# A change to a kernel

A Trainium2 kernel in Tile for eight cores. Each change is traced through the code before it is run; then its result is given, and at the end why.

## The inputs

From the reference program:

~~~python
D_MODEL = 2048
BATCH = 1
SEQ = 512
DEPTH = 1
MEM_LEN = 256
HEAD_DIM = 128
MOBA_HEADS = 8
MOBA_BLOCK = 256
MOBA_TOPK = 3
MOBA_Q_CHUNK = 16
DIL_CONFIGS = ((128, 1), (512, 4), (2048, 16))
DIL_HEADS_PER_GROUP = 4
MEM_HEADS = 4
MEM_HEAD_DIM = 256
ROPE_THETA = 10000.0
RMS_EPS = 1e-6
NEG = -1e30
N_BRANCH = 3
W_A = MOBA_HEADS * HEAD_DIM
W_B_QKV = len(DIL_CONFIGS) * DIL_HEADS_PER_GROUP * HEAD_DIM
W_B_OUT = DIL_HEADS_PER_GROUP * HEAD_DIM
W_M = MEM_HEADS * MEM_HEAD_DIM
IN_SPLITS = (W_A, W_A, W_A, W_A, W_B_QKV, W_B_QKV, W_B_QKV, W_B_OUT, W_M, W_M, N_BRANCH * D_MODEL)
IN_WIDTH = sum(IN_SPLITS)
kernel_name = "hybrid_moba_dilated_memory_gated"
_drawn_inputs = setup_float32
def setup_float32(seed: int = 0) -> dict:
    key = jax.random.key(0)
    ks = jax.random.split(key, 11)
    f32 = jnp.float32
    x = jax.random.normal(ks[0], (BATCH, SEQ, D_MODEL), f32)
    mem = jax.random.normal(ks[1], (BATCH, MEM_LEN, D_MODEL), f32)
    norm_in_g = 1.0 + 0.05 * jax.random.normal(ks[2], (DEPTH, D_MODEL), f32)
    norm_mem_g = 1.0 + 0.05 * jax.random.normal(ks[3], (D_MODEL,), f32)
    w_in = jax.random.normal(ks[4], (DEPTH, D_MODEL, IN_WIDTH), f32) * D_MODEL ** -0.5
    w_mem_kv = jax.random.normal(ks[5], (DEPTH, D_MODEL, 2 * W_M), f32) * D_MODEL ** -0.5
    w_proj_a = jax.random.normal(ks[6], (DEPTH, W_A, D_MODEL), f32) * W_A ** -0.5
    w_proj_b = jax.random.normal(ks[7], (DEPTH, W_B_OUT, D_MODEL), f32) * W_B_OUT ** -0.5
    w_proj_m = jax.random.normal(ks[8], (DEPTH, W_M, D_MODEL), f32) * W_M ** -0.5
    w_out = jax.random.normal(ks[9], (DEPTH, D_MODEL, D_MODEL), f32) * D_MODEL ** -0.5
    norm_final_g = 1.0 + 0.05 * jax.random.normal(ks[10], (D_MODEL,), f32)
    return {"x": x, "mem": mem, "norm_in_g": norm_in_g, "norm_mem_g": norm_mem_g,
            "w_in": w_in, "w_mem_kv": w_mem_kv, "w_proj_a": w_proj_a, "w_proj_b": w_proj_b,
            "w_proj_m": w_proj_m, "w_out": w_out, "norm_final_g": norm_final_g}
def setup_float32(seed=0):
    import zlib
    import numpy as np
    out = dict(_drawn_inputs(seed))
    spreads = {}
    factors = {'norm_in_g': 7.58, 'norm_mem_g': 8.0}
    for name, (base, spread) in spreads.items():
        noise = np.random.default_rng([zlib.crc32(name.encode()), seed]).standard_normal(out[name].shape)
        drawn = base * np.exp(spread * noise) if base else spread * noise
        out[name] = __import__('jax').numpy.asarray(drawn.astype(out[name].dtype))
    for name, factor in factors.items():
        out[name] = (out[name] * factor).astype(out[name].dtype)
    return out
def setup_inputs():
    return {k: jnp.asarray(v).astype(jnp.bfloat16) for k, v in setup_float32(0).items()}
~~~

## The kernel

This version passes the check below.

~~~python
import numpy as np
import ml_dtypes
from concourse import bass, mybir
BF, F16, F32 = mybir.dt.bfloat16, mybir.dt.float16, mybir.dt.float32
AF = mybir.ActivationFunctionType
OP = mybir.AluOpType
AX = mybir.AxisListType
ALL8 = ("core_a", "core_b", "hbm")
P = 128
NK = 16
D = 2048
EPS = 1e-6
NEG = -1e30
QA, KA, VA, ZA, QB, KB, VB, ZB, QM, ZM, GT = (
    0, 1024, 2048, 3072, 4096, 5632, 7168, 8704, 9216, 10240, 11264)
def input_shard_spec():
    return {
        "w_proj_a": (None, None, ALL8),
        "w_proj_b": (None, None, ALL8),
        "w_proj_m": (None, None, ALL8),
        "w_out": (None, None, ALL8),
        "w_mem_kv": (None, None, ALL8),
        "norm_final_g": (ALL8,),
    }
def _tables():
    pos = np.arange(512)
    seq = 2 * (pos % 256) + pos // 256
    half = 64
    inv = (np.float32(10000.0) ** (-np.arange(half, dtype=np.float32) / np.float32(half))).astype(np.float32)
    ang = (seq.astype(np.float32)[:, None] * inv[None, :]).astype(np.float32)
    cos = np.cos(ang).astype(np.float32).T
    sin = np.sin(ang).astype(np.float32).T
    rope = np.concatenate([np.concatenate([cos, cos], 0), np.concatenate([sin, sin], 0)], 1)
    perm = np.zeros((P, P), np.float32)
    for m in range(64):
        perm[m + 64, m] = -1.0
        perm[m, m + 64] = 1.0
    ident = np.eye(P, dtype=np.float32)
    s_q = seq.reshape(4, P)
    mask_a = np.zeros((P, 4, 512), np.float32)
    for qt in range(4):
        mask_a[:, qt, :] = np.where(seq[None, :] <= s_q[qt][:, None], 0.0, NEG)
    mask_b = np.zeros((2, P, 1536), np.float32)
    for par in range(2):
        own = 2 * np.arange(256) + par
        for t in range(2):
            sq = own[t * P:(t + 1) * P][:, None]
            allk = seq if t else np.concatenate([seq[0:128], seq[256:384]])
            ownk = own[: (t + 1) * P]
            parts = []
            for keys, win, dil in ((allk, 128, 1), (ownk, 512, 4), (ownk, 2048, 16)):
                dl = sq - keys[None, :]
                parts.append(np.where((dl >= 0) & (dl % dil == 0) & (dl <= win), 0.0, NEG))
            full = np.concatenate(parts, 1)
            if t == 0:
                mask_b[par, :, 0:512] = full
            else:
                mask_b[par, :, 512:1536] = full
    bf = ml_dtypes.bfloat16
    return (rope.astype(np.float16), perm.astype(np.float16), ident,
            mask_a.reshape(P, 2048).astype(bf), mask_b.reshape(2 * P, 1536).astype(bf))
def kernel(tc, ins, outs):
    nc = tc.nc
    out = outs[0][0]
    x, mem, w = ins["x"][0], ins["mem"][0], ins["w_in"][0]
    rope_np, perm_np, ident_np, mask_a_np, mask_b_np = _tables()
    rope_d = nc.inline_tensor(rope_np, name="rope_tab")
    perm_d = nc.inline_tensor(perm_np, name="perm_tab")
    ma_d = nc.inline_tensor(mask_a_np, name="mask_a_tab")
    mb_d = nc.inline_tensor(mask_b_np, name="mask_b_tab")
    pid = nc.sync.partition_id()
    vpid = nc.vector.partition_id()
    vpar, vpair = vpid % 2, vpid // 2
    par = pid % 2
    pair = pid // 2
    c128 = lambda base: bass.ds(base + pid * P, P)
    h128 = lambda base: bass.ds(base + pair * P, P)
    groups = [list(range(8))]
    RW = 272
    with (
        tc.sbuf_pool(name="one", bufs=1) as one,
        tc.sbuf_pool(name="wp", bufs=8) as wpool,
        tc.sbuf_pool(name="wk", bufs=2) as wk,
        tc.psum_pool(name="ps", bufs=1) as ps,
    ):
        def acc(n=512):
            return ps.tile([P, n], F32, name="acc", tag="acc", bufs=6)
        def tp(shape, dt):
            return ps.tile(shape, dt, name="tp", tag="tp", bufs=2)
        gmat = one.tile([32, P], BF, name="gmat")
        nc.scalar.dma_start(out=gmat[0:16, :], in_=ins["norm_in_g"][0].rearrange("(k p) -> k p", p=P))
        nc.scalar.dma_start(out=gmat[16:32, :], in_=ins["norm_mem_g"][:].rearrange("(k p) -> k p", p=P))
        xs = one.tile([P, 4, D], BF, name="xs", tag="xs")
        wg = one.tile([P, NK, 2, 256], BF, name="wg", tag="wg")
        xv = x.rearrange("(ih p two) d -> p two ih d", two=2, p=P)
        wv = w.rearrange("(k p) c -> p k c", p=P)
        def load_x(pr, k0, k1):
            nc.sync.dma_start(out=xs[:, 2 * pr:2 * pr + 2, k0 * P:k1 * P], in_=xv[:, pr, :, k0 * P:k1 * P])
        def load_wg(k0, k1):
            for i, br in ((0, 0), (1, 2)):
                nc.sync.dma_start(out=wg[:, k0:k1, i, :], in_=wv[:, k0:k1, bass.ds(GT + br * D + pid * 256, 256)])
        load_x(0, 0, 8)
        load_x(0, 8, 12)
        load_x(0, 12, 16)
        load_wg(0, 2)
        load_wg(2, 4)
        load_wg(4, 8)
        load_x(1, 0, 8)
        load_wg(8, 12)
        load_x(1, 8, 16)
        load_wg(12, 16)
        ms = one.tile([P, 2, D], BF, name="ms", tag="ms")
        nc.sync.dma_start(out=ms[:], in_=mem.rearrange("(t p) d -> p t d", p=P))
        def load_w(src, sl, wide=False):
            n = 256 if wide else P
            t = wpool.tile([P, NK, n], BF, name="w2" if wide else "w", tag="w2" if wide else "w", bufs=2 if wide else 9)
            nc.sync.dma_start(out=t[:], in_=src[:, :, sl])
            return t
        def load_at(dst, sl):
            nc.sync.dma_start(out=dst, in_=wv[:, :, sl])
            return dst
        kvv = ins["w_mem_kv"][0].rearrange("(k p) c -> p k c", p=P)
        ropeo = one.tile([P, 512], F16, name="ropeo")
        for i in range(2):
            nc.sync.dma_start(out=ropeo[:, i * 256:(i + 1) * 256],
                              in_=rope_d[:, bass.ds(i * 512 + par * 256, 256)])
        perm = one.tile([P, P], F16, name="perm")
        nc.sync.dma_start(out=perm[:], in_=perm_d[:, :])
        w_kb0 = load_w(wv, h128(KB))
        w_vb0 = load_w(wv, h128(VB))
        w_mkv = load_w(kvv, slice(0, 256), True)
        w_qm = load_w(wv, bass.ds(QM + pair * 256, 256), True)
        rope_t = one.tile([P, 1024], F16, name="rope", tag="u10")
        nc.sync.dma_start(out=rope_t[:], in_=rope_d[:, :])
        w_ka = load_w(wv, c128(KA))
        w_qa = load_w(wv, c128(QA))
        wx = one.tile([P, NK, 512], BF, name="wx", tag="xs")
        w_zm = load_at(wx[:, :, 0:256], bass.ds(ZM + pair * 256, 256))
        w_va = load_at(wx[:, :, 256:384], c128(VA))
        maska = one.tile([P, 4, 512], BF, name="maska", tag="u11")
        nc.sync.dma_start(out=maska[:], in_=ma_d[:, :].rearrange("p (q s) -> p q s", q=4))
        w_za = load_at(wx[:, :, 384:512], c128(ZA))
        w_kb1 = load_w(wv, h128(KB + 512))
        w_kb2 = load_w(wv, h128(KB + 1024))
        w_vb1 = load_w(wv, h128(VB + 512))
        w_vb2 = load_w(wv, h128(VB + 1024))
        w_qb = [load_w(wv, h128(QB + g * 512)) for g in range(3)]
        maskb = one.tile([P, 1536], BF, name="maskb")
        nc.sync.dma_start(out=maskb[:], in_=mb_d[bass.ds(par * P, P), :])
        w_zb = load_w(wv, h128(ZB))
        wlate = one.tile([P, 32, 256], BF, name="wlate", tag="wg")
        wpa, wpm, wo = wlate[:, 0:8], wlate[:, 8:16], wlate[:, 16:32]
        wpb = one.tile([P, 4, 256], BF, name="wpb")
        wgb = load_w(wv, bass.ds(GT + D + pid * 256, 256), True)
        for dst, nm in ((wpm, "w_proj_m"), (wpa, "w_proj_a"), (wpb[:], "w_proj_b"), (wo, "w_out")):
            nc.sync.dma_start(out=dst, in_=ins[nm][0].rearrange("(k p) c -> p k c", p=P))
        gf = one.tile([P, 256], BF, name="gf")
        nc.sync.dma_start(out=gf[:], in_=ins["norm_final_g"][:].unsqueeze(0).broadcast_to([P, 256]))
        xres = one.tile([P, 4, 256], BF, name="xres")
        for pr in range(2):
            nc.sync.dma_start(out=xres[:, 2 * pr:2 * pr + 2, :], in_=xv[:, pr, :, bass.ds(pid * 256, 256)])
        onh = one.tile([P, P], F16, name="onh")
        nc.gpsimd.memset(onh[:], 1.0)
        mhalf = one.tile([P, 4], F32, name="mhalf")
        nc.gpsimd.memset(mhalf[:], -0.5)
        idh = one.tile([P, P], F16, name="idh")
        nc.gpsimd.affine_select(out=idh[:], in_=onh[:], pattern=[[1, P]], compare_op=OP.is_equal, fill=0.0,
                                base=0, channel_multiplier=-1)
        gps = tp([P, 32], F32)
        nc.tensor.matmul(gps[:], lhsT=gmat[:], rhs=idh[0:32, 0:32], start=True, stop=True)
        gcol = one.tile([P, 32], F32, name="gcol")
        nc.scalar.copy(out=gcol[:], in_=gps[:])
        def rstd_of(ssum, n):
            v = wk.tile([P, n], F32, name="rsv", tag="rsv")
            nc.vector.tensor_scalar(out=v[:], in0=ssum, scalar1=1.0 / D, scalar2=EPS, op0=OP.mult, op1=OP.add)
            r = wk.tile([P, n], F32, name="rsr", tag="rsr")
            nc.gpsimd.tensor_tensor(out=r[:], in0=v[:], in1=mhalf[:, 0:n], op=OP.pow)
            return r
        hT = one.tile([P, NK, 512], F16, name="hT", tag="hT")
        hO = one.tile([P, NK, 256], F16, name="hO")
        ssx = one.tile([P, 4, 4], F32, name="ssx")
        mT = one.tile([P, NK, 256], F16, name="mT", tag="mT")
        xn16 = xs[:].bitcast(F16)
        mn = ms[:].bitcast(F16)
        gacc = [acc() for _ in range(4)]
        def square_sum(src, dst, act, n):
            junk = wk.tile([P, 1024], BF, name="junk", tag="pj")
            if act:
                nc.scalar.activation(out=junk[:, 0:n], in_=src, func=AF.Square, accum_out=dst)
            else:
                nc.vector.tensor_tensor_reduce(out=junk[:, 0:n], in0=src, in1=src, scale=1.0, scalar=0.0,
                                               op0=OP.mult, op1=OP.add, accum_out=dst)
        def row_stats(src, t0, ss):
            ch = ((0, 512), (512, 1024), (1024, 1536), (1536, 2048))
            for c, (lo, hi) in enumerate(ch):
                for t in range(2):
                    square_sum(src[:, t0 + t, lo:hi], ss[:, t, c:c + 1], t == 0, hi - lo)
            sr = wk.tile([P, 2], F32, name="sr", tag="sr")
            nc.vector.tensor_reduce(out=sr[:], in_=ss, axis=AX.X, op=OP.add)
            return rstd_of(sr[:], 2)
        def scale_rows(src, dst, t0, r, c):
            lo = c * 512
            for t in range(2):
                nc.vector.tensor_scalar(out=dst[:, t0 + t, lo:lo + 512], in0=src[:, t0 + t, lo:lo + 512],
                                        scalar1=r[:, t:t + 1], scalar2=None, op0=OP.mult)
        def to_T(src, t0, k, dst, g0, act=1):
            if (k // 2) % 2:
                t_ps = acc()[:].bitcast(F16)[:, 0:512].rearrange("p (a t q) -> p a t q", a=2, t=2)
            else:
                t_ps = tp([P, 2, 2, P], F16)[:]
            for kk in range(2):
                for t in range(2):
                    nc.tensor.transpose(t_ps[:, kk, t, :], src[:, t0 + t, (k + kk) * P:(k + kk + 1) * P], idh[:])
            for kk in range(2):
                i = t_ps[:, kk].rearrange("p t q -> p (t q)")
                if kk == act:
                    nc.scalar.mul(out=dst[:, k + kk, :], in_=i, mul=gcol[:, g0 + k + kk:g0 + k + kk + 1])
                else:
                    nc.vector.tensor_scalar(out=dst[:, k + kk, :], in0=i, scalar1=gcol[:, g0 + k + kk:g0 + k + kk + 1],
                                            scalar2=None, op0=OP.mult)
        def gates(h, k):
            for kk in (k, k + 1):
                for i in range(2):
                    for dt in range(2):
                        nc.tensor.matmul(gacc[i * 2 + dt][:, h * 256:(h + 1) * 256], lhsT=wg[:, kk, i, dt * P:(dt + 1) * P],
                                         rhs=hT[:, kk, h * 256:(h + 1) * 256], start=(kk == 0), stop=(kk == NK - 1))
        steps = [(h, k) for h in range(2) for k in range(0, NK, 2)]
        rx = {}
        def bring(i):
            h, k = steps[i]
            if k == 0:
                rx[h] = row_stats(xs, 2 * h, ssx[:, 2 * h:2 * h + 2, :])
            if k % 4 == 0:
                scale_rows(xs, xn16, 2 * h, rx[h], k // 4)
            to_T(xn16, 2 * h, k, hT[:, :, h * 256:(h + 1) * 256], 0)
        bring(0)
        bring(1)
        for i, (h, k) in enumerate(steps):
            if i + 2 < len(steps):
                bring(i + 2)
            gates(h, k)
        ssm = one.tile([P, 2, 4], F32, name="ssm")
        rm = row_stats(ms, 0, ssm[:])
        for c in range(4):
            scale_rows(ms, mn, 0, rm, c)
        for q in range(4):
            nc.vector.tensor_copy(out=hO[:, 4 * q:4 * q + 4, :], in_=hT[:, 4 * q:4 * q + 4, bass.ds(vpar * 256, 256)])
        tgt = one.tile([P, 3, 2, 512], F16, name="tgt")
        for j in range(4):
            nc.scalar.activation(out=tgt[:, 2 * (j // 2), j % 2, :], in_=gacc[j][:], func=AF.Tanh, scale=0.5)
        def proj(wt, rhs, n):
            a = acc()
            for k in range(NK):
                nc.tensor.matmul(a[:, 0:n], lhsT=wt[:, k, :], rhs=rhs[:, k, :], start=(k == 0), stop=(k == NK - 1))
            return a
        def proj_v(wts, lhs, ts):
            a = acc()
            n = len(wts) * P
            for i, t in enumerate(ts):
                for j, wt in enumerate(wts):
                    o = i * n + j * P
                    for k in range(NK):
                        nc.tensor.matmul(a[:, o:o + P], lhsT=lhs[:, k, t * P:(t + 1) * P], rhs=wt[:, k, :],
                                         start=(k == 0), stop=(k == NK - 1))
            return a
        def roped(a, n, cs, sn, dst):
            q16 = wk.tile([P, n], F16, name="q16", tag="q16")
            nc.scalar.copy(out=q16[:], in_=a[:, 0:n])
            rot = tp([P, n], F32)
            nc.tensor.matmul(rot[:], lhsT=perm[:], rhs=q16[:], start=True, stop=True)
            t1 = wk.tile([P, n], F16, name="t1", tag="t1")
            nc.vector.tensor_tensor(out=t1[:], in0=q16[:], in1=cs, op=OP.mult)
            t2 = wk.tile([P, n], F16, name="t2", tag="t2")
            nc.vector.tensor_tensor(out=t2[:], in0=rot[:], in1=sn, op=OP.mult)
            nc.vector.tensor_tensor(out=dst, in0=t1[:], in1=t2[:], op=OP.add)
        def silu2(a, n, dst):
            t = wk.tile([P, n], F16, name="zt", tag="zt")
            nc.scalar.activation(out=t[:], in_=a[:, 0:n], func=AF.Tanh, scale=0.5)
            nc.vector.scalar_tensor_tensor(out=dst, in0=t[:], scalar=1.0, in1=a[:, 0:n], op0=OP.add, op1=OP.mult)
        def softmax(sm, n, mx, sc):
            nb = wk.tile([P, 1], F32, name="nb", tag="nb", bufs=4)
            nc.vector.tensor_scalar(out=nb[:], in0=mx, scalar1=-sc, scalar2=None, op0=OP.mult)
            pr = wk.tile([P, n], F16, name="pr", tag="pj")
            l = wk.tile([P, 1], F32, name="l", tag="l", bufs=4)
            nc.scalar.activation(out=pr[:], in_=sm, func=AF.Exp, bias=nb[:], scale=sc, accum_out=l[:])
            rl = wk.tile([P, 1], F32, name="rl", tag="rl", bufs=4)
            nc.vector.reciprocal(out=rl[:], in_=l[:])
            nc.vector.tensor_scalar(out=pr[:], in0=pr[:], scalar1=rl[:], scalar2=None, op0=OP.mult)
            return pr
        def masked(sm, a, mask, mx):
            nc.vector.tensor_tensor_reduce(out=sm, in0=a, in1=mask, scale=1.0, scalar=-3e38,
                                           op0=OP.add, op1=OP.max, accum_out=mx)
        def transposed(pr, nblk, dst=None):
            if dst is None:
                pt = wk.tile([P, nblk, P], F16, name="pt", tag="pt")
                dst = pt[:]
            for g in range(0, nblk, 4):
                m = min(4, nblk - g)
                t_ps = tp([P, m, P], F16)
                for b in range(m):
                    nc.tensor.transpose(t_ps[:, b, :], pr[:, (g + b) * P:(g + b + 1) * P], idh[:])
                nc.vector.tensor_copy(out=dst[:, g:g + m, :], in_=t_ps[:])
            return dst
        sc = float(P) ** -0.5
        cosf, sinf = rope_t[:, 0:512], rope_t[:, 512:1024]
        coso, sino = ropeo[:, 0:256], ropeo[:, 256:512]
        mkva = one.tile([P, 8, 512], F16, name="mkva", tag="ms")
        kv0a = one.tile([P, 8, 512], F16, name="kv0a", tag="kv0a")
        with tc.collective(replica_groups=groups, shared_outs=[kv0a[:], mkva[:]], sems=2, stream="early") as cc:
            skv0 = one.tile([P, 512], F16, name="skv0")
            roped(proj(w_kb0, hO, 256), 256, coso, sino, skv0[:, 0:256])
            nc.scalar.copy(out=skv0[:, 256:512], in_=proj_v([w_vb0], hO, (0, 1))[:, 0:256])
            inc = cc.remote_dma_broadcast_einops(kv0a[:], skv0[:], remote_sem=cc.sems[0], repeat="R p c -> S p R c")
            cc.wait_inc(cc.sems[0], inc, acquire=[kv0a[:]])
            for k in range(0, NK, 2):
                to_T(mn, 0, k, mT, 16)
            smkv = one.tile([P, 512], F16, name="smkv")
            for et in range(2):
                nc.scalar.copy(out=smkv[:, et * 256:(et + 1) * 256], in_=proj(w_mkv[:, :, et * P:(et + 1) * P], mT, 256)[:, 0:256])
            inc = cc.remote_dma_broadcast_einops(mkva[:], smkv[:], remote_sem=cc.sems[1], repeat="R p c -> S p R c")
            cc.wait_inc(cc.sems[1], inc, acquire=[mkva[:]])
        qmT = one.tile([P, 2, 256], F16, name="qmT")
        for et in range(2):
            nc.scalar.copy(out=qmT[:, et, :], in_=proj(w_qm[:, :, et * P:(et + 1) * P], hO, 256)[:, 0:256])
        ka = one.tile([P, 512], F16, name="ka")
        roped(proj(w_ka, hT, 512), 512, cosf, sinf, ka[:])
        mk = one.tile([P, 2, 256], F16, name="mk")
        nc.vector.tensor_copy(out=mk[:].rearrange("p e m -> p (e m)"), in_=mkva[:, bass.ds(vpair, 1), :].rearrange("p o c -> p (o c)"))
        mvt = one.tile([P, 2, 256], F16, name="mvt")
        nc.vector.tensor_copy(out=mvt[:].rearrange("p e m -> p (e m)"), in_=mkva[:, bass.ds(vpair + 4, 1), :].rearrange("p o c -> p (o c)"))
        mv_ps = tp([P, 2, 2, P], F16)
        for mt in range(2):
            for et in range(2):
                nc.tensor.transpose(mv_ps[:, mt, et, :], mvt[:, et, mt * P:(mt + 1) * P], idh[:])
        mv = one.tile([P, 2, 256], F16, name="mv")
        nc.vector.tensor_copy(out=mv[:].rearrange("p t c -> p (t c)"), in_=mv_ps[:].rearrange("p t e c -> p (t e c)"))
        zmt = one.tile([P, 2, 256], F32, name="zmt", tag="u00")
        yM = one.tile([P, 8, 2, 256], BF, name="yM", tag="mT")
        yB = one.tile([P, 8, 256], BF, name="yB", tag="ms")
        kv0 = one.tile([P, 2, 512], F16, name="kv0")
        nc.vector.tensor_copy(out=kv0[:], in_=kv0a[:, bass.ds(vpair * 2, 2), :])
        yA = one.tile([P, 8, 512], BF, name="yA", tag="kv0a")
        mallt = one.tile([P, 4, 8, 256], BF, name="mallt", tag="xs")
        with tc.collective(replica_groups=groups, shared_outs=[yM[:], yB[:], yA[:], mallt[:]], sems=7, stream="mid") as cc:
            def gather(i, dst, src, pat):
                inc = cc.remote_dma_broadcast_einops(dst, src, remote_sem=cc.sems[i], repeat=pat)
                cc.wait_inc(cc.sems[i], inc, acquire=[dst])
            s_m = []
            for t in range(2):
                a = acc()
                for et in range(2):
                    nc.tensor.matmul(a[:, 0:256], lhsT=qmT[:, et, t * P:(t + 1) * P], rhs=mk[:, et, :],
                                     start=(et == 0), stop=(et == 1))
                s_m.append(a)
            qa = one.tile([P, 512], F16, name="qa")
            roped(proj(w_qa, hT, 512), 512, cosf, sinf, qa[:])
            for et in range(2):
                silu2(proj(w_zm[:, :, et * P:(et + 1) * P], hO, 256), 256, zmt[:, et, :])
            ptm = one.tile([P, 2, 2, P], F16, name="ptm")
            for t in range(2):
                mx = wk.tile([P, 1], F32, name="mx", tag="mx", bufs=4)
                nc.vector.tensor_reduce(out=mx[:], in_=s_m[t][:, 0:256], axis=AX.X, op=OP.max)
                pr = softmax(s_m[t][:, 0:256], 256, mx[:], 1.0 / 16.0)
                transposed(pr, 2, ptm[:, :, t, :])
            ym = one.tile([P, 2, 256], BF, name="ym")
            for et in range(2):
                a = acc()
                for mt in range(2):
                    nc.tensor.matmul(a[:, 0:256], lhsT=mv[:, mt, et * P:(et + 1) * P],
                                     rhs=ptm[:, mt, :, :].rearrange("p t q -> p (t q)"), start=(mt == 0), stop=(mt == 1))
                nc.vector.tensor_tensor(out=ym[:, et, :], in0=a[:, 0:256], in1=zmt[:, et, :], op=OP.mult)
            gather(0, yM[:], ym[:], "R p e q -> S p R e q")
            va = one.tile([P, 4, P], F16, name="va")
            nc.scalar.copy(out=va[:].rearrange("p t c -> p (t c)"), in_=proj_v([w_va], hT, range(4))[:])
            zat = one.tile([P, 512], F32, name="zat", tag="u01")
            yacc = acc()
            def a_scores(qt):
                full = qt % 2 == 1
                n = 512 if full else 256
                a = acc()
                if full:
                    rhs, mk_ = ka[:], maska[:, qt, :]
                else:
                    rhs = ka[:].rearrange("p (r i) -> p r i", r=2)[:, :, 0:P]
                    mk_ = maska[:, qt, :].rearrange("p (r i) -> p r i", r=2)[:, :, 0:P]
                av = a[:, 0:n] if full else a[:, 0:n].rearrange("p (r i) -> p r i", r=2)
                nc.tensor.matmul(av, lhsT=qa[:, qt * P:(qt + 1) * P], rhs=rhs, start=True, stop=True)
                sm = wk.tile([P, n], F32, name="sm", tag="sm")
                mx = wk.tile([P, 1], F32, name="mx", tag="mx", bufs=4)
                masked(sm[:] if full else sm[:].rearrange("p (r i) -> p r i", r=2), av, mk_, mx[:])
                return softmax(sm[:], n, mx[:], sc)
            def a_out(qt, pr):
                tiles = [0, 1, 2, 3] if qt % 2 else [0, 2]
                pt = transposed(pr, len(tiles))
                for b, vt in enumerate(tiles):
                    nc.tensor.matmul(yacc[:, qt * P:(qt + 1) * P], lhsT=va[:, vt, :], rhs=pt[:, b, :],
                                     start=(b == 0), stop=(b == len(tiles) - 1))
            prs = [a_scores(0), a_scores(1)]
            silu2(proj(w_za, hT, 512), 512, zat[:])
            a_out(0, prs[0])
            prs.append(a_scores(2))
            a_out(1, prs[1])
            prs.append(a_scores(3))
            kb1 = one.tile([P, 256], F16, name="kb1")
            roped(proj(w_kb1, hO, 256), 256, coso, sino, kb1[:])
            a_out(2, prs[2])
            kb2 = one.tile([P, 256], F16, name="kb2")
            roped(proj(w_kb2, hO, 256), 256, coso, sino, kb2[:])
            a_out(3, prs[3])
            ya = one.tile([P, 512], BF, name="ya")
            nc.vector.tensor_tensor(out=ya[:], in0=yacc[:], in1=zat[:], op=OP.mult)
            gather(1, yA[:], ya[:], "R p q -> S p R q")
            vg = one.tile([P, 2, 256], F16, name="vg")
            nc.scalar.copy(out=vg[:].rearrange("p t c -> p (t c)"), in_=proj_v([w_vb1, w_vb2], hO, (0, 1))[:])
            qb = [one.tile([P, 256], F16, name=f"qb{g}") for g in range(3)]
            for g in range(3):
                roped(proj(w_qb[g], hO, 256), 256, coso, sino, qb[g][:])
            kb0 = kv0[:, :, 0:256]
            vb0 = lambda r, ih: kv0[:, r, 256 + ih * P:256 + (ih + 1) * P]
            s0 = acc()
            nc.tensor.matmul(s0[:, 0:256].rearrange("p (r i) -> p r i", r=2), lhsT=qb[0][:, 0:P],
                             rhs=kb0[:, :, 0:P], start=True, stop=True)
            nc.tensor.matmul(s0[:, 256:384], lhsT=qb[1][:, 0:P], rhs=kb1[:, 0:P], start=True, stop=True)
            nc.tensor.matmul(s0[:, 384:512], lhsT=qb[2][:, 0:P], rhs=kb2[:, 0:P], start=True, stop=True)
            s1a, s1b = acc(), acc()
            nc.tensor.matmul(s1a[:].rearrange("p (r i) -> p r i", r=2), lhsT=qb[0][:, P:256], rhs=kb0, start=True, stop=True)
            nc.tensor.matmul(s1b[:, 0:256], lhsT=qb[1][:, P:256], rhs=kb1[:], start=True, stop=True)
            nc.tensor.matmul(s1b[:, 256:512], lhsT=qb[2][:, P:256], rhs=kb2[:], start=True, stop=True)
            sm0 = wk.tile([P, 512], F32, name="sm0", tag="sm")
            mx0 = wk.tile([P, 1], F32, name="mx", tag="mx", bufs=4)
            masked(sm0[:], s0[:], maskb[:, 0:512], mx0[:])
            pr0 = softmax(sm0[:], 512, mx0[:], sc)
            sm1 = wk.tile([P, 1024], F32, name="sm1", tag="sm")
            m2 = wk.tile([P, 2], F32, name="m2", tag="m2")
            masked(sm1[:, 0:512], s1a[:], maskb[:, 512:1024], m2[:, 0:1])
            masked(sm1[:, 512:1024], s1b[:], maskb[:, 1024:1536], m2[:, 1:2])
            mx1 = wk.tile([P, 1], F32, name="mx", tag="mx", bufs=4)
            nc.vector.tensor_tensor(out=mx1[:], in0=m2[:, 0:1], in1=m2[:, 1:2], op=OP.max)
            pr1 = softmax(sm1[:], 1024, mx1[:], sc)
            zbt = one.tile([P, 256], F32, name="zbt")
            silu2(proj(w_zb, hO, 256), 256, zbt[:])
            yb_ps = acc()
            def b_out(t, pr):
                if t == 0:
                    vts = [vb0(0, 0), vb0(1, 0), vg[:, 0, 0:P], vg[:, 0, P:]]
                else:
                    vts = [vb0(r, ih) for r in range(2) for ih in range(2)]
                    vts += [vg[:, 0, 0:P], vg[:, 1, 0:P], vg[:, 0, P:], vg[:, 1, P:]]
                pt = transposed(pr, len(vts))
                for b, vt in enumerate(vts):
                    nc.tensor.matmul(yb_ps[:, t * P:(t + 1) * P], lhsT=vt, rhs=pt[:, b, :],
                                     start=(b == 0), stop=(b == len(vts) - 1))
            def proj_am(hf, dt):
                a = acc()
                dsl = slice(dt * P, (dt + 1) * P)
                for j in range(8):
                    nc.tensor.matmul(a[:, 256:512], lhsT=wpm[:, j, dsl], rhs=yM[:, (j // 2) * 2 + hf, j % 2, :],
                                     start=(j == 0), stop=(j == 7))
                for j in range(8):
                    nc.tensor.matmul(a[:, 0:256], lhsT=wpa[:, j, dsl], rhs=yA[:, j, hf * 256:(hf + 1) * 256],
                                     start=(j == 0), stop=(j == 7))
                u = one.tile([P, 2, 256], F32, name=f"u{hf}{dt}", tag=f"u{hf}{dt}")
                for br, o in ((0, 0), (2, 1)):
                    nc.vector.scalar_tensor_tensor(out=u[:, o, :], in0=tgt[:, br, dt, hf * 256:(hf + 1) * 256], scalar=1.0,
                                                   in1=a[:, o * 256:(o + 1) * 256], op0=OP.add, op1=OP.mult)
                nc.gpsimd.tensor_tensor(out=u[:, 0, :], in0=u[:, 0, :], in1=u[:, 1, :], op=OP.add)
                return u
            def gate_b(dt):
                a = proj(wgb[:, :, dt * P:(dt + 1) * P], hT, 512)
                nc.scalar.activation(out=tgt[:, 1, dt, :], in_=a[:], func=AF.Tanh, scale=0.5)
            gate_b(0)
            b_out(0, pr0)
            b_out(1, pr1)
            yb = one.tile([P, 256], BF, name="yb")
            nc.vector.tensor_tensor(out=yb[:], in0=yb_ps[:, 0:256], in1=zbt[:], op=OP.mult)
            gather(2, yB[:], yb[:], "R p q -> S p R q")
            gate_b(1)
            for hf in range(2):
                us = [proj_am(hf, dt) for dt in range(2)]
                a = acc()
                mg = wk.tile([P, 2, 2, P], BF, name="mg", tag="mg")
                for dt in range(2):
                    for j in range(4):
                        nc.tensor.matmul(a[:, dt * 256:(dt + 1) * 256], lhsT=wpb[:, j, dt * P:(dt + 1) * P],
                                         rhs=yB[:, 2 * j + hf, :], start=(j == 0), stop=(j == 3))
                    tb = wk.tile([P, 256], F32, name="tb", tag="q16")
                    nc.vector.scalar_tensor_tensor(out=tb[:], in0=tgt[:, 1, dt, hf * 256:(hf + 1) * 256], scalar=1.0,
                                                   in1=a[:, dt * 256:(dt + 1) * 256], op0=OP.add, op1=OP.mult)
                    nc.vector.tensor_tensor(out=mg[:, :, dt, :], in0=us[dt][:, 0, :].rearrange("p (t q) -> p t q", t=2),
                                            in1=tb[:].rearrange("p (t q) -> p t q", t=2), op=OP.add)
                for ih in range(2):
                    t = 2 * hf + ih
                    gather(3 + t, mallt[:, t], mg[:, ih].rearrange("p d q -> p (d q)"), "R p q -> S p R q")
        ov = out.rearrange("(ih p two) d -> two ih p d", two=2, p=P)
        rcvt = one.tile([P, 4, 8, RW // 2], F32, name="rcvt", tag="hT")
        with tc.collective(replica_groups=groups, shared_outs=[rcvt[:]], sems=4, stream="late") as cc:
            for t in range(4):
                a = acc()
                for j in range(8):
                    for dt in range(2):
                        nc.tensor.matmul(a[:, 0:256], lhsT=mallt[:, t, j, dt * P:(dt + 1) * P], rhs=wo[:, 2 * j + dt, :],
                                         start=(dt == 0 and j == 0), stop=(dt == 1 and j == 7))
                xn = wk.tile([P, 256], F32, name="xn", tag="t1")
                nc.vector.scalar_tensor_tensor(out=xn[:], in0=a[:, 0:256], scalar=0.25, in1=xres[:, t, :], op0=OP.mult, op1=OP.add)
                snd = one.tile([P, RW // 2], F32, name=f"snd{t}")
                nc.gpsimd.memset(snd[:, 129:RW // 2], 0.0)
                junk2 = wk.tile([P, 256], BF, name="junk2", tag="zt")
                nc.scalar.activation(out=junk2[:], in_=xn[:], func=AF.Square, accum_out=snd[:, 128:129])
                nc.vector.tensor_tensor(out=snd[:, 0:128].bitcast(BF), in0=xn[:], in1=gf[:], op=OP.mult)
                rcv = rcvt[:, t]
                inc = cc.remote_dma_broadcast_einops(rcv, snd[:], remote_sem=cc.sems[t], repeat="R p c -> S p R c")
                cc.wait_inc(cc.sems[t], inc, acquire=[rcv])
                ssf = wk.tile([P, 1], F32, name="ssf", tag="ssf")
                nc.vector.tensor_reduce(out=ssf[:], in_=rcv[:, :, 128:129].rearrange("p r o -> p (r o)"), axis=AX.X, op=OP.add)
                vf = wk.tile([P, 1], F32, name="vf", tag="vf")
                nc.vector.tensor_scalar(out=vf[:], in0=ssf[:], scalar1=1.0 / D, scalar2=EPS, op0=OP.mult, op1=OP.add)
                sf = wk.tile([P, 1], F32, name="sf", tag="sf")
                nc.scalar.activation(out=sf[:], in_=vf[:], func=AF.Sqrt)
                rf = wk.tile([P, 1], F32, name="rf", tag="rf")
                nc.vector.reciprocal(out=rf[:], in_=sf[:])
                ot = wpool.tile([P, 8, 256], BF, name="ot", tag="w", bufs=9)
                nc.vector.tensor_scalar(out=ot[:], in0=rcv[:, :, 0:128].bitcast(BF), scalar1=rf[:], scalar2=None, op0=OP.mult)
                nc.sync.dma_start(out=ov[t // 2, t % 2], in_=ot[:].rearrange("p r c -> p (r c)"))
~~~

## The check

Each version is built for the chip and then run in the instruction-level simulator with its race detector on. The run must end, and the outputs must be finite and agree with the reference within bounds. A version can fail by a data race, a semaphore race, a deadlock, NaN or inf, wrong values, a read of memory that it has not written, or a refusal by the build. The simulator fills memory that was never written with NaN and refuses most reads of bytes that still belong to an earlier tile. Tile gives a tile its slot at its first write; tiles of one tag take their slots in the order in which the code first writes them, while other ready work may be reordered; a deadlock over slots is found when the kernel is built.

## Change 1, to the kernel above

~~~diff
--- before.py
+++ after.py
@@ -113,7 +113,7 @@
         nc.sync.dma_start(out=ms[:], in_=mem.rearrange("(t p) d -> p t d", p=P))
         def load_w(src, sl, wide=False):
             n = 256 if wide else P
-            t = wpool.tile([P, NK, n], BF, name="w2" if wide else "w", tag="w2" if wide else "w", bufs=2 if wide else 9)
+            t = wpool.tile([P, NK, n], BF, name="w2" if wide else "w", tag="w2" if wide else "w", bufs=2 if wide else 7)
             nc.sync.dma_start(out=t[:], in_=src[:, :, sl])
             return t
         def load_at(dst, sl):
@@ -129,25 +129,25 @@
         w_kb0 = load_w(wv, h128(KB))
         w_vb0 = load_w(wv, h128(VB))
         w_mkv = load_w(kvv, slice(0, 256), True)
-        w_qm = load_w(wv, bass.ds(QM + pair * 256, 256), True)
+        wx = one.tile([P, NK, 512], BF, name="wx", tag="xs")
+        w_ka = load_at(wx[:, :, 0:128], c128(KA))
         rope_t = one.tile([P, 1024], F16, name="rope", tag="u10")
         nc.sync.dma_start(out=rope_t[:], in_=rope_d[:, :])
-        w_ka = load_w(wv, c128(KA))
-        w_qa = load_w(wv, c128(QA))
-        wx = one.tile([P, NK, 512], BF, name="wx", tag="xs")
-        w_zm = load_at(wx[:, :, 0:256], bass.ds(ZM + pair * 256, 256))
-        w_va = load_at(wx[:, :, 256:384], c128(VA))
+        w_qa = load_at(wx[:, :, 128:256], c128(QA))
         maska = one.tile([P, 4, 512], BF, name="maska", tag="u11")
         nc.sync.dma_start(out=maska[:], in_=ma_d[:, :].rearrange("p (q s) -> p q s", q=4))
+        w_va = load_at(wx[:, :, 256:384], c128(VA))
         w_za = load_at(wx[:, :, 384:512], c128(ZA))
         w_kb1 = load_w(wv, h128(KB + 512))
         w_kb2 = load_w(wv, h128(KB + 1024))
         w_vb1 = load_w(wv, h128(VB + 512))
         w_vb2 = load_w(wv, h128(VB + 1024))
         w_qb = [load_w(wv, h128(QB + g * 512)) for g in range(3)]
+        w_qm = load_w(wv, bass.ds(QM + pair * 256, 256), True)
+        w_zb = load_w(wv, h128(ZB))
+        w_zm = load_w(wv, bass.ds(ZM + pair * 256, 256), True)
         maskb = one.tile([P, 1536], BF, name="maskb")
         nc.sync.dma_start(out=maskb[:], in_=mb_d[bass.ds(par * P, P), :])
-        w_zb = load_w(wv, h128(ZB))
         wlate = one.tile([P, 32, 256], BF, name="wlate", tag="wg")
         wpa, wpm, wo = wlate[:, 0:8], wlate[:, 8:16], wlate[:, 16:32]
         wpb = one.tile([P, 4, 256], BF, name="wpb")
@@ -277,10 +277,10 @@
             t = wk.tile([P, n], F16, name="zt", tag="zt")
             nc.scalar.activation(out=t[:], in_=a[:, 0:n], func=AF.Tanh, scale=0.5)
             nc.vector.scalar_tensor_tensor(out=dst, in0=t[:], scalar=1.0, in1=a[:, 0:n], op0=OP.add, op1=OP.mult)
-        def softmax(sm, n, mx, sc):
+        def softmax(sm, n, mx, sc, tag="pj"):
             nb = wk.tile([P, 1], F32, name="nb", tag="nb", bufs=4)
             nc.vector.tensor_scalar(out=nb[:], in0=mx, scalar1=-sc, scalar2=None, op0=OP.mult)
-            pr = wk.tile([P, n], F16, name="pr", tag="pj")
+            pr = wk.tile([P, n], F16, name="pr", tag=tag)
             l = wk.tile([P, 1], F32, name="l", tag="l", bufs=4)
             nc.scalar.activation(out=pr[:], in_=sm, func=AF.Exp, bias=nb[:], scale=sc, accum_out=l[:])
             rl = wk.tile([P, 1], F32, name="rl", tag="rl", bufs=4)
@@ -304,72 +304,35 @@
         sc = float(P) ** -0.5
         cosf, sinf = rope_t[:, 0:512], rope_t[:, 512:1024]
         coso, sino = ropeo[:, 0:256], ropeo[:, 256:512]
-        mkva = one.tile([P, 8, 512], F16, name="mkva", tag="ms")
+        mkva = one.tile([P, 8, 512], F16, name="mkva")
         kv0a = one.tile([P, 8, 512], F16, name="kv0a", tag="kv0a")
         with tc.collective(replica_groups=groups, shared_outs=[kv0a[:], mkva[:]], sems=2, stream="early") as cc:
-            skv0 = one.tile([P, 512], F16, name="skv0")
+            skv0 = one.tile([P, 512], F16, name="skv0", tag="skv0")
             roped(proj(w_kb0, hO, 256), 256, coso, sino, skv0[:, 0:256])
             nc.scalar.copy(out=skv0[:, 256:512], in_=proj_v([w_vb0], hO, (0, 1))[:, 0:256])
             inc = cc.remote_dma_broadcast_einops(kv0a[:], skv0[:], remote_sem=cc.sems[0], repeat="R p c -> S p R c")
             cc.wait_inc(cc.sems[0], inc, acquire=[kv0a[:]])
             for k in range(0, NK, 2):
                 to_T(mn, 0, k, mT, 16)
-            smkv = one.tile([P, 512], F16, name="smkv")
+            smkv = one.tile([P, 512], F16, name="smkv", tag="smkv")
             for et in range(2):
                 nc.scalar.copy(out=smkv[:, et * 256:(et + 1) * 256], in_=proj(w_mkv[:, :, et * P:(et + 1) * P], mT, 256)[:, 0:256])
             inc = cc.remote_dma_broadcast_einops(mkva[:], smkv[:], remote_sem=cc.sems[1], repeat="R p c -> S p R c")
             cc.wait_inc(cc.sems[1], inc, acquire=[mkva[:]])
-        qmT = one.tile([P, 2, 256], F16, name="qmT")
-        for et in range(2):
-            nc.scalar.copy(out=qmT[:, et, :], in_=proj(w_qm[:, :, et * P:(et + 1) * P], hO, 256)[:, 0:256])
-        ka = one.tile([P, 512], F16, name="ka")
-        roped(proj(w_ka, hT, 512), 512, cosf, sinf, ka[:])
-        mk = one.tile([P, 2, 256], F16, name="mk")
-        nc.vector.tensor_copy(out=mk[:].rearrange("p e m -> p (e m)"), in_=mkva[:, bass.ds(vpair, 1), :].rearrange("p o c -> p (o c)"))
-        mvt = one.tile([P, 2, 256], F16, name="mvt")
-        nc.vector.tensor_copy(out=mvt[:].rearrange("p e m -> p (e m)"), in_=mkva[:, bass.ds(vpair + 4, 1), :].rearrange("p o c -> p (o c)"))
-        mv_ps = tp([P, 2, 2, P], F16)
-        for mt in range(2):
-            for et in range(2):
-                nc.tensor.transpose(mv_ps[:, mt, et, :], mvt[:, et, mt * P:(mt + 1) * P], idh[:])
-        mv = one.tile([P, 2, 256], F16, name="mv")
-        nc.vector.tensor_copy(out=mv[:].rearrange("p t c -> p (t c)"), in_=mv_ps[:].rearrange("p t e c -> p (t e c)"))
         zmt = one.tile([P, 2, 256], F32, name="zmt", tag="u00")
         yM = one.tile([P, 8, 2, 256], BF, name="yM", tag="mT")
-        yB = one.tile([P, 8, 256], BF, name="yB", tag="ms")
+        yB = one.tile([P, 8, 256], BF, name="yB")
         kv0 = one.tile([P, 2, 512], F16, name="kv0")
-        nc.vector.tensor_copy(out=kv0[:], in_=kv0a[:, bass.ds(vpair * 2, 2), :])
-        yA = one.tile([P, 8, 512], BF, name="yA", tag="kv0a")
+        yA = one.tile([P, 8, 512], BF, name="yA", tag="ms")
         mallt = one.tile([P, 4, 8, 256], BF, name="mallt", tag="xs")
         with tc.collective(replica_groups=groups, shared_outs=[yM[:], yB[:], yA[:], mallt[:]], sems=7, stream="mid") as cc:
             def gather(i, dst, src, pat):
                 inc = cc.remote_dma_broadcast_einops(dst, src, remote_sem=cc.sems[i], repeat=pat)
                 cc.wait_inc(cc.sems[i], inc, acquire=[dst])
-            s_m = []
-            for t in range(2):
-                a = acc()
-                for et in range(2):
-                    nc.tensor.matmul(a[:, 0:256], lhsT=qmT[:, et, t * P:(t + 1) * P], rhs=mk[:, et, :],
-                                     start=(et == 0), stop=(et == 1))
-                s_m.append(a)
+            ka = one.tile([P, 512], F16, name="ka")
+            roped(proj(w_ka, hT, 512), 512, cosf, sinf, ka[:])
             qa = one.tile([P, 512], F16, name="qa")
             roped(proj(w_qa, hT, 512), 512, cosf, sinf, qa[:])
-            for et in range(2):
-                silu2(proj(w_zm[:, :, et * P:(et + 1) * P], hO, 256), 256, zmt[:, et, :])
-            ptm = one.tile([P, 2, 2, P], F16, name="ptm")
-            for t in range(2):
-                mx = wk.tile([P, 1], F32, name="mx", tag="mx", bufs=4)
-                nc.vector.tensor_reduce(out=mx[:], in_=s_m[t][:, 0:256], axis=AX.X, op=OP.max)
-                pr = softmax(s_m[t][:, 0:256], 256, mx[:], 1.0 / 16.0)
-                transposed(pr, 2, ptm[:, :, t, :])
-            ym = one.tile([P, 2, 256], BF, name="ym")
-            for et in range(2):
-                a = acc()
-                for mt in range(2):
-                    nc.tensor.matmul(a[:, 0:256], lhsT=mv[:, mt, et * P:(et + 1) * P],
-                                     rhs=ptm[:, mt, :, :].rearrange("p t q -> p (t q)"), start=(mt == 0), stop=(mt == 1))
-                nc.vector.tensor_tensor(out=ym[:, et, :], in0=a[:, 0:256], in1=zmt[:, et, :], op=OP.mult)
-            gather(0, yM[:], ym[:], "R p e q -> S p R e q")
             va = one.tile([P, 4, P], F16, name="va")
             nc.scalar.copy(out=va[:].rearrange("p t c -> p (t c)"), in_=proj_v([w_va], hT, range(4))[:])
             zat = one.tile([P, 512], F32, name="zat", tag="u01")
@@ -415,6 +378,27 @@
             qb = [one.tile([P, 256], F16, name=f"qb{g}") for g in range(3)]
             for g in range(3):
                 roped(proj(w_qb[g], hO, 256), 256, coso, sino, qb[g][:])
+            qmT = one.tile([P, 2, 256], F16, name="qmT")
+            for et in range(2):
+                nc.scalar.copy(out=qmT[:, et, :], in_=proj(w_qm[:, :, et * P:(et + 1) * P], hO, 256)[:, 0:256])
+            mk = one.tile([P, 2, 256], F16, name="mk", tag="skv0")
+            nc.vector.tensor_copy(out=mk[:].rearrange("p e m -> p (e m)"), in_=mkva[:, bass.ds(vpair, 1), :].rearrange("p o c -> p (o c)"))
+            mvt = one.tile([P, 2, 256], F16, name="mvt", tag="smkv")
+            nc.vector.tensor_copy(out=mvt[:].rearrange("p e m -> p (e m)"), in_=mkva[:, bass.ds(vpair + 4, 1), :].rearrange("p o c -> p (o c)"))
+            mv_ps = tp([P, 2, 2, P], F16)
+            for mt in range(2):
+                for et in range(2):
+                    nc.tensor.transpose(mv_ps[:, mt, et, :], mvt[:, et, mt * P:(mt + 1) * P], idh[:])
+            mv = one.tile([P, 2, 256], F16, name="mv")
+            nc.vector.tensor_copy(out=mv[:].rearrange("p t c -> p (t c)"), in_=mv_ps[:].rearrange("p t e c -> p (t e c)"))
+            s_m = []
+            for t in range(2):
+                a = acc()
+                for et in range(2):
+                    nc.tensor.matmul(a[:, 0:256], lhsT=qmT[:, et, t * P:(t + 1) * P], rhs=mk[:, et, :],
+                                     start=(et == 0), stop=(et == 1))
+                s_m.append(a)
+            nc.vector.tensor_copy(out=kv0[:], in_=kv0a[:, bass.ds(vpair * 2, 2), :])
             kb0 = kv0[:, :, 0:256]
             vb0 = lambda r, ih: kv0[:, r, 256 + ih * P:256 + (ih + 1) * P]
             s0 = acc()
@@ -430,13 +414,29 @@
             mx0 = wk.tile([P, 1], F32, name="mx", tag="mx", bufs=4)
             masked(sm0[:], s0[:], maskb[:, 0:512], mx0[:])
             pr0 = softmax(sm0[:], 512, mx0[:], sc)
-            sm1 = wk.tile([P, 1024], F32, name="sm1", tag="sm")
+            sm1 = wpool.tile([P, 1024], F32, name="sm1", tag="w", bufs=7)
             m2 = wk.tile([P, 2], F32, name="m2", tag="m2")
             masked(sm1[:, 0:512], s1a[:], maskb[:, 512:1024], m2[:, 0:1])
             masked(sm1[:, 512:1024], s1b[:], maskb[:, 1024:1536], m2[:, 1:2])
             mx1 = wk.tile([P, 1], F32, name="mx", tag="mx", bufs=4)
             nc.vector.tensor_tensor(out=mx1[:], in0=m2[:, 0:1], in1=m2[:, 1:2], op=OP.max)
             pr1 = softmax(sm1[:], 1024, mx1[:], sc)
+            for et in range(2):
+                silu2(proj(w_zm[:, :, et * P:(et + 1) * P], hO, 256), 256, zmt[:, et, :])
+            ptm = one.tile([P, 2, 2, P], F16, name="ptm")
+            for t in range(2):
+                mx = wk.tile([P, 1], F32, name="mx", tag="mx", bufs=4)
+                nc.vector.tensor_reduce(out=mx[:], in_=s_m[t][:, 0:256], axis=AX.X, op=OP.max)
+                pr = softmax(s_m[t][:, 0:256], 256, mx[:], 1.0 / 16.0, "prm")
+                transposed(pr, 2, ptm[:, :, t, :])
+            ym = one.tile([P, 2, 256], BF, name="ym")
+            for et in range(2):
+                a = acc()
+                for mt in range(2):
+                    nc.tensor.matmul(a[:, 0:256], lhsT=mv[:, mt, et * P:(et + 1) * P],
+                                     rhs=ptm[:, mt, :, :].rearrange("p t q -> p (t q)"), start=(mt == 0), stop=(mt == 1))
+                nc.vector.tensor_tensor(out=ym[:, et, :], in0=a[:, 0:256], in1=zmt[:, et, :], op=OP.mult)
+            gather(0, yM[:], ym[:], "R p e q -> S p R e q")
             zbt = one.tile([P, 256], F32, name="zbt")
             silu2(proj(w_zb, hO, 256), 256, zbt[:])
             yb_ps = acc()
@@ -518,6 +518,6 @@
                 nc.scalar.activation(out=sf[:], in_=vf[:], func=AF.Sqrt)
                 rf = wk.tile([P, 1], F32, name="rf", tag="rf")
                 nc.vector.reciprocal(out=rf[:], in_=sf[:])
-                ot = wpool.tile([P, 8, 256], BF, name="ot", tag="w", bufs=9)
+                ot = wpool.tile([P, 8, 256], BF, name="ot", tag="w", bufs=7)
                 nc.vector.tensor_scalar(out=ot[:], in0=rcv[:, :, 0:128].bitcast(BF), scalar1=rf[:], scalar2=None, op0=OP.mult)
                 nc.sync.dma_start(out=ov[t // 2, t % 2], in_=ot[:].rearrange("p r c -> p (r c)"))
~~~

### Trace

1. The diff, in order.
- `load_w`: tag "w" goes from 9 slots to 7.
- Loads: `wx` (tag "xs") now holds ka, qa, va, za. `w_qm` and `w_zm` become wide tiles (tag "w2", 2 slots). `w_zb` moves ahead of `maskb`.
- `softmax` gains a `tag` argument.
- `mkva` leaves tag "ms". `skv0` and `smkv` get tags.
- `yB` gets its own slot, and `yA` moves from tag "kv0a" to tag "ms".
- The ka projection, the `mk`/`mvt`/`mv` code, the qm projection, the `s_m` scores, the `kv0` copy, the memory softmax and `gather(0)` all move later, into "mid".
- `mk` takes tag "skv0", `mvt` takes tag "smkv", `sm1` takes tag "w", and the memory `pr` takes tag "prm". `ot` uses 7 slots.

2. Tag "w". First writes in order: kb0, vb0, kb1, kb2, vb1, vb2, qb0 fill seven slots. Then qb1 needs kb0's release (read by `proj(w_kb0, hO, 256)` in "early"), and qb2 needs vb0's (`proj_v([w_vb0], ...)`). `w_zb` needs the next release, kb1, read by `roped(proj(w_kb1, hO, 256), ...)`. That projection needs only `hO`, `perm` and `ropeo`, all available earlier. The eleventh tile, `sm1`, takes kb2's slot or another freed one. kb2 is read before the qb projections, so well before `masked(sm1[:, 0:512], ...)`. The four `ot` tiles follow vb1, vb2 and the rest. No cycle.

3. Can `w_zb`'s wait stall the sync queue around something that kb1 needs? Behind it stand `w_zm`, `maskb`, wlate, wpb, `wgb`, gf and xres. Before kb1's projection the code needs ka, qa, va, za and `maska`, all issued ahead of `w_zb`. `maskb` is first read by `masked(sm0[:], ...)`, after kb1. This closes.

4. Tag "w2": `w_mkv`, `w_qm`, `w_zm`, `wgb`. `w_zm` takes mkv's slot after the `smkv` projections. `wgb` takes qm's slot after the `qmT` loop. The `qmT` loop needs `w_qm` and `hO` only. `gate_b(0)`, the first reader of `wgb`, comes after `gather(0)`. The wlate loads behind `wgb` serve `proj_am` and later code. No cycle.

5. `wx` waits for the xs reads, which end in the transposes of `bring`. Everything that those need (load_x, load_wg, norms) is issued earlier. Column ranges: ka 0:128, qa 128:256, va 256:384, za 384:512, which are disjoint and sum to 512. `proj` indexes `wt[:, k, :]` with 128 columns, as before. `w_zm` as a wide tile is sliced `[:, :, et*P:(et+1)*P]`, and 256 columns suffice.

6. Space, per partition. Tag w: -8192. mkva alone: +8192. yB alone: +4096. Tag sm: maximum 4096 to 2048, two slots, -4096. prm: 512 × 2 = +1024. mk and mvt folded into others: -2048. Net -1024 bytes. `sm1` is 1024 × 4 = 4096 bytes, exactly a "w" slot (16 × 128 × 2). `yA` is 8 × 512 × 2 = 8192, exactly "ms" (2 × 2048 × 2). It fits.

7. PSUM "acc", 6 slots. `yacc` is released after `ya`. Then s_m[0], s_m[1], s0, s1a, s1b are live: five. `proj(w_zm)` et=0 takes the sixth. Would et=1 have to wait for s_m[0], whose softmax is coded after it? That holds only under strict rotation. The passing loop holds the four `gacc` accumulators while `to_T` takes many more "acc" tiles, so slots come from whichever are free, and s0, s1a and s1b are freed by their `masked` calls. If nothing had been freed, the et=0 slot would free after its own `silu2`. `ym` accumulators and `yb_ps` follow after s_m is read. This closes.

8. Tag "pj", 2 slots: `pr0` and `pr1` stay live until `b_out`, which comes after the memory softmax. With the default tag the memory `pr` would need a third slot before its release; `"prm"` avoids that. With dst given, `transposed` takes no pt tile. The mx, nb, l and rl tags have 4 slots each, and their values die within each softmax. `mx0` is read before the next allocation.

9. `mk` over `skv0` and `mvt` over `smkv`. The old tiles are sources of remote broadcasts, so the question is whether the new write can overtake an outgoing read. `wait_inc` counts arrivals, which alone does not prove that this core's sends to others finished. The broadcast is, however, an accessor of `skv0`, and a tile's slot is released only after all its accessors. The library's bookkeeping of that send is not printed. `mk` is also written only after the qb projections in code. No printed line shows a missing wait.

10. `yA` over "ms": peers write there remotely. Local reads of `mn` are `to_T(mn, ...)` in "early", finished before any use of `yA`. In the passing code `mkva` was remotely written over the same `ms`, and `yM` still sits over `mT`, so readiness across cores is tied to the slot's release. `mallt` over `xs` waits for reads of `w_ka`, `w_qa`, `w_va` and `w_za`; none depends on a gather, so even one common readiness for all four outputs makes no cycle.

11. Moved reads. `mk`, `mvt` and `kv0` read `mkva` and `kv0a` after both early waits with `acquire`, and neither slot is now reused. `mv` is written before the `ym` matmuls, and `zmt` before the `ym` multiply. `zmt` (u00) is read before `proj_am(0, 0)` writes u00; rope (u10) is last read at qa, maska (u11) at a_scores(3).

12. Semaphores. The gather order becomes 1, 0, 2, then 3 to 6, the same on every core, each on its own `cc.sems[i]`. `proj_am` reads `yM` and `yA` after both waits. Arithmetic is unchanged.

13. Weighing: no step found a fault. The riskiest new access is `mk` written over `skv0` after its broadcast; the shared tag makes Tile wait for `skv0`'s accessors. The forecast is a pass, with remaining doubt on that release and on the scheduler's order of slots.

Verdict before the run: it passes the check (chance of passing: 82 in 100).

### Result

The version passed the check.

## Why change 1 passed

A near version deadlocked:

~~~text
concourse.bass_interp.DeadlockException: Deadlock detected!
Tile pr_1288 (needed by I-1290, InstActivation from kernel.py::285) is waiting for a slot of tag 'pj' of pool 'wk' (bufs=2); all of that tag's slots are held by pr_1223, pr_1237.
If the tiles on a line above must be live at the same time, raise bufs= for their tag or give some of them another tag.
Core 0, ins I-1292, InstReciprocal from kernel.py::287 deadlocked waiting for instruction I-1290, InstActivation from kernel.py::285 to complete in instruction I-1292
Core 0, ins I-1293, InstTensorScalarPtr from kernel.py::288 deadlocked waiting for instruction I-1292, InstReciprocal from kernel.py::287 to complete in instruction I-1293
[cut]
~~~

From that version to this one (the hunks that bear on the fault; 3 others are left out):

~~~diff
--- before.py
+++ after.py
@@ -278,8 +278,8 @@
             nc.scalar.activation(out=t[:], in_=a[:, 0:n], func=AF.Tanh, scale=0.5)
             nc.vector.scalar_tensor_tensor(out=dst, in0=t[:], scalar=1.0, in1=a[:, 0:n], op0=OP.add, op1=OP.mult)
-        def softmax(sm, n, mx, sc):
+        def softmax(sm, n, mx, sc, tag="pj"):
             nb = wk.tile([P, 1], F32, name="nb", tag="nb", bufs=4)
             nc.vector.tensor_scalar(out=nb[:], in0=mx, scalar1=-sc, scalar2=None, op0=OP.mult)
-            pr = wk.tile([P, n], F16, name="pr", tag="pj")
+            pr = wk.tile([P, n], F16, name="pr", tag=tag)
             l = wk.tile([P, 1], F32, name="l", tag="l", bufs=4)
             nc.scalar.activation(out=pr[:], in_=sm, func=AF.Exp, bias=nb[:], scale=sc, accum_out=l[:])
@@ -428,5 +428,5 @@
                 mx = wk.tile([P, 1], F32, name="mx", tag="mx", bufs=4)
                 nc.vector.tensor_reduce(out=mx[:], in_=s_m[t][:, 0:256], axis=AX.X, op=OP.max)
-                pr = softmax(s_m[t][:, 0:256], 256, mx[:], 1.0 / 16.0)
+                pr = softmax(s_m[t][:, 0:256], 256, mx[:], 1.0 / 16.0, "prm")
                 transposed(pr, 2, ptm[:, :, t, :])
             ym = one.tile([P, 2, 256], BF, name="ym")
~~~

The place most likely to break was tag "pj" with its two slots. `pr0 = softmax(sm0[:], 512, mx0[:], sc)` and `pr1 = softmax(sm1[:], 1024, mx1[:], sc)` take both, and each is released only after its transposes in `b_out(0, pr0)` and `b_out(1, pr1)`. The moved memory softmax is coded between those calls and asks for more tiles. The line that keeps it right is `pr = softmax(s_m[t][:, 0:256], 256, mx[:], 1.0 / 16.0, "prm")`, with `tag=tag` inside `softmax`: these tiles draw on another tag's two slots, and each is released by `transposed(pr, 2, ptm[:, :, t, :])` in the same trip.

The near version lacks that argument. Its message says `pr_1288`, needed by an activation, waits for tag 'pj' (bufs=2), held by `pr_1223` and `pr_1237`; the printed hunks retag the memory `pr` alone, and the tiles of "pj" whose last readers are coded after it are `pr0` and `pr1`. The holders are freed by tensor-engine transposes. Likely these stand behind the memory transposes, which need the waiting tile: both write tiles of tag "tp", which take their slots in the order in which the code first writes them. The rule comes from the message: tiles of one tag live together must not exceed its bufs. In the kernel before the change the memory softmax ran first, and its `transposed` freed each tile at once.

The trace in hindsight. Step 8 decided it: it counted `pr0` and `pr1` as both slots of "pj" and named the third tile before `b_out`.

False: step 1's "`w_qm` and `w_zm` become wide tiles (tag "w2", 2 slots)". `w_qm` was already loaded with `True`, so it was a "w2" tile before; its load only moves later, and only `w_zm` changes from a part of `wx` to a wide tile. Step 1 also says that all the listed pieces move "into "mid"": the `s_m` scores, the memory softmax and `gather(0)` already stood inside "mid" and only move later in it. Neither slip changes the counts of step 4 or step 8.

Recounted: step 6's net is 8192 + 4096 + 1024 − 8192 − 4096 − 2048 = −1024 bytes, as stated. Step 2's eleventh "w" tile is `sm1`, also right.

Step 9 rested on unprinted send bookkeeping, and step 7 on free-slot choice. The pass settles both for the checker on this build; a run on a chip: not run. Step 13 named `mk` over `skv0` as riskiest; the near version's message points to "pj".

To carry over. When a block that takes a tile from a shared tag is moved between the making and the last read of other tiles of that tag, count the tiles live at once against bufs, and check whether the holders' last readers are coded after the block.
